# A change to a kernel

A Trainium2 kernel in raw Bass. Each change is traced through the code before it is run; then its result is given, and at the end why.

## The inputs

From the reference program:

~~~python
D_MODEL = 2048
BATCH = 1
SEQ = 256
DEPTH = 2
CHUNK = 64
N_MIXERS = 2
N_ATTN_LAYERS = (DEPTH + 1) // 2
N_GLA_LAYERS = DEPTH // 2
DIFF_HEAD_DIM = 128
DIFF_HEADS = D_MODEL // (2 * DIFF_HEAD_DIM)
Q_BLOCK = 128
GLA_HEADS = 4
GLA_KEY_DIM = D_MODEL // 2
GLA_VAL_DIM = D_MODEL
GLA_DK = GLA_KEY_DIM // GLA_HEADS
GLA_DV = GLA_VAL_DIM // GLA_HEADS
GLA_GATE_RANK = 16
GLA_GATE_TAU = 16.0
D_FF = 4 * D_MODEL
DN_ALPHA = (2.0 * DEPTH) ** 0.25
DN_BETA = (8.0 * DEPTH) ** -0.25
LN_EPS = 1e-5
RMS_EPS = 1e-6
kernel_name = "hybrid_diffattn_gla_deepnorm_encoder"
_drawn_inputs = setup_inputs
def setup_inputs(seed: int = 0) -> dict:
    key = jax.random.key(seed)
    ks = jax.random.split(key, 20)
    D = D_MODEL
    NA, NG = N_ATTN_LAYERS, N_GLA_LAYERS
    def nrm(k, shape, scale):
        return jax.random.normal(k, shape, jnp.float32) * scale
    x = nrm(ks[0], (BATCH, SEQ, D), 1.0)
    qk_cols = 4 * DIFF_HEADS * DIFF_HEAD_DIM
    v_cols = 2 * DIFF_HEADS * DIFF_HEAD_DIM
    attn_w_qkv = jnp.concatenate(
        [nrm(ks[1], (NA, D, qk_cols), D ** -0.5),
         nrm(ks[2], (NA, D, v_cols), D ** -0.5 * DN_BETA)], axis=-1)
    attn_w_o = nrm(ks[3], (NA, v_cols, D), v_cols ** -0.5 * DN_BETA)
    attn_lambda = nrm(ks[4], (NA, 4, DIFF_HEAD_DIM), 0.1)
    attn_subln = 1.0 + nrm(ks[5], (NA, 2 * DIFF_HEAD_DIM), 0.01)
    gla_w_in = jnp.concatenate(
        [nrm(ks[6], (NG, D, 2 * GLA_KEY_DIM), D ** -0.5),
         nrm(ks[7], (NG, D, GLA_VAL_DIM), D ** -0.5 * DN_BETA),
         nrm(ks[8], (NG, D, GLA_VAL_DIM), D ** -0.5),
         nrm(ks[9], (NG, D, GLA_GATE_RANK), D ** -0.5)], axis=-1)
    gla_w_gk2 = nrm(ks[10], (NG, GLA_GATE_RANK, GLA_KEY_DIM), GLA_GATE_RANK ** -0.5)
    gla_b_gk = nrm(ks[11], (NG, GLA_KEY_DIM), 0.01)
    gla_norm = 1.0 + nrm(ks[12], (NG, GLA_DV), 0.01)
    gla_w_o = nrm(ks[13], (NG, GLA_VAL_DIM, D), GLA_VAL_DIM ** -0.5 * DN_BETA)
    mlp_w1 = nrm(ks[14], (DEPTH, D, D_FF), D ** -0.5 * DN_BETA)
    mlp_w2 = nrm(ks[15], (DEPTH, D_FF, D), D_FF ** -0.5 * DN_BETA)
    ln_g = 1.0 + nrm(ks[16], (DEPTH, 2, D), 0.01)
    ln_b = nrm(ks[17], (DEPTH, 2, D), 0.01)
    return {"x": x,
            "attn_w_qkv": attn_w_qkv, "attn_w_o": attn_w_o,
            "attn_lambda": attn_lambda, "attn_subln": attn_subln,
            "gla_w_in": gla_w_in, "gla_w_gk2": gla_w_gk2, "gla_b_gk": gla_b_gk,
            "gla_norm": gla_norm, "gla_w_o": gla_w_o,
            "mlp_w1": mlp_w1, "mlp_w2": mlp_w2,
            "ln_g": ln_g, "ln_b": ln_b}
def setup_inputs(seed=0):
    import zlib
    import numpy as np
    out = dict(_drawn_inputs(seed))
    spreads = {}
    factors = {'attn_subln': 8.0, 'gla_b_gk': 8.0, 'gla_norm': 8.0, 'ln_g': 2.692, 'ln_b': 2.732}
    for name, (base, spread) in spreads.items():
        noise = np.random.default_rng([zlib.crc32(name.encode()), seed]).standard_normal(out[name].shape)
        drawn = base * np.exp(spread * noise) if base else spread * noise
        out[name] = __import__('jax').numpy.asarray(drawn.astype(out[name].dtype))
    for name, factor in factors.items():
        out[name] = (out[name] * factor).astype(out[name].dtype)
    return out
~~~

## The kernel

This version passes the check below. Parts that the changes do not touch are left out, as marked.

~~~python
import math
from contextlib import ExitStack
import concourse.bass as bass
from concourse import mybir
F32 = mybir.dt.float32
F32R = mybir.dt.float32r
ALU = mybir.AluOpType
ACT = mybir.ActivationFunctionType
P = 128
D = 2048
SEQ = 256
TB = SEQ // P
KT = D // P
COLS = 512
TILES = 4
KPT = KT // TILES
QUARTERS = D // COLS
DEPTH = 2
FF = 4 * D
CHUNKS = FF // D
# ... lines 21 to 32 left out
RANK = 16
TAU = 16.0
GLA_Q_SCALE = DK ** -0.5
# ... lines 36 to 59 stand in the diff
    ctx = ExitStack()
    with ctx:
        def sb(name, shape, dt=F32):
# ... lines 63 to 65 left out
        raw = sb("raw", [P, TILES, KPT, COLS])
        hi = sb("hi", [P, TILES, KPT, COLS], F32R)
        lo = sb("lo", [P, TILES, KPT, COLS], F32R)
        X = sb("X", [P, KT, 2, SEQ], F32R)
        res = sb("res", [P, TB, D])
# ... lines 71 to 73 left out
        F = nc.alloc_sbuf_tensor_at("F", [P, KT, 2, SEQ], F32R, offset=f_at)
# ... lines 75 to 83 left out
        ln_stats = sb("ln_stats", [P, TB, QUARTERS, 6])
# ... lines 85 to 137 left out
        ps = ctx.enter_context(nc.psum_tensor("ps", [P, 8, COLS], F32))
        x_loaded = [sem(f"x_loaded{q}") for q in range(QUARTERS)]
        raw_full = [sem(f"raw_full{j}") for j in range(TILES)]
# ... lines 141 to 148 left out
        hi_ready = sem("hi_ready")
        lo_ready = sem("lo_ready")
# ... lines 151 to 153 left out
        halves_added = sem("halves_added")
        res_added = sem("res_added")
        ln_dve = sem("ln_dve")
# ... lines 157 to 168 left out
        form_lo = sem("form_lo")
        w_summed = sem("w_summed")
# ... lines 171 to 225 left out
        w_2 = [mlp_w2[m].rearrange("(t p) n -> p t n", p=P) for m in range(DEPTH)]
        x_rows = x[0].rearrange("(t p) n -> p t n", p=P)
        out_rows = out[0].rearrange("(t p) n -> p t n", p=P)
        def blk(t):
            return slice(t * P, (t + 1) * P)
        def place(L, i):
            return (i % TB, i // TB) if L == 0 else (i // QUARTERS, i % QUARTERS)
        block = ctx.enter_context(nc.Block())
        @block.sync
        def _(sp):
            def load_group(g, w, col, row=0):
                for j in range(TILES):
# ... lines 238 to 252 stand in the diff
                for t in range(TB):
                    sp.dma_start(res[:, t, c], x_rows[:, t, c]).then_inc(x_loaded[q], 16)
                if q:
                    sp.dma_start(raw[:, q], w_qkv[:, KPT * q:KPT * (q + 1), 0:COLS]).then_inc(raw_full[q], 16)
            load_group(1, w_qkv, D)
            with sp.Fori(0, PAIRS - 1) as c:
                load_group(3 * c + 2, w_qkv, 2 * D + COLS * c)
                load_group(3 * c + 3, w_qkv, COLS * c + COLS)
                load_group(3 * c + 4, w_qkv, COLS * c + (D + COLS))
            load_group(3 * PAIRS - 1, w_qkv, 2 * D + COLS * (PAIRS - 1))
            with sp.Fori(0, QUARTERS) as q:
                load_group(q + G_WO, w_o, COLS * q)
            def load_mlp(m):
# ... lines 266 to 275 stand in the diff
            with sp.Fori(0, GLA_HEADS) as h:
                load_group(2 * h + G_VR, w_in, COLS * h + 2 * KEY)
                load_group(2 * h + (G_VR + 1), w_in, COLS * h + (2 * KEY + D))
            with sp.Fori(0, QUARTERS) as q:
                load_group(q + G_GWO, w_go, COLS * q)
            load_mlp(1)
            for i in range(TB * QUARTERS):
                t, q = place(4, i)
                c = slice(q * COLS, (q + 1) * COLS)
                sp.wait_ge(ln_quarter, 8 * 3 + i + 1)
                sp.dma_start(out_rows[:, t, c], res[:, t, c]).then_inc(out_stored, 16)
            sp.wait_ge(out_stored, 16 * TB * QUARTERS)
        @block.gpsimd
        def _(pool):
# ... lines 290 to 333 left out
            pool.wait_ge(w_used, 4 * (G_MLP[0] + STEP * (CHUNKS - 1) + 6))
# ... lines 335 to 378 left out
        def _(pe):
            def mm(o, w, m, start, stop):
                return pe.matmul(o, w, m, start=start, stop=stop)
            def rows_pass(g, t, acts, after=None):
                acc = ps[:, 4 * t, :]
                for j in range(TILES):
                    if t == 0:
                        pe.wait_ge(lo_ready, 4 * g + j + 1)
                    for k in range(KPT):
                        a = 4 * j + k
                        first, last = a == 0, a == KT - 1
                        mm(acc, acts[:, a, 0, blk(t)], hi[:, j, k, :], first, False)
                        mm(acc, acts[:, a, 0, blk(t)], lo[:, j, k, :], False, False)
                        m = mm(acc, acts[:, a, 1, blk(t)], hi[:, j, k, :], False, last)
                    if t == 1:
                        m.then_inc(w_used, 1)
                    elif j == TILES - 1:
                        m.then_inc(first_block_done, 1)
                    if after and (t, j) in after:
                        after[t, j]()
            def rows_late(g, acts, ready, bank_free, after=None):
                for t, tiles in ((0, (0, 1, 2)), (1, (0, 1, 2)), (0, (3,)), (1, (3,))):
                    for j in tiles:
# ... lines 402 to 406 left out
                        acc = ps[:, 4 * t, :]
# ... lines 408 to 444 left out
            def cols_by_block(g, L, after=None):
                turn = {(0, 1, 3): 4, (0, 3, 0): 5, (1, 0, 1): 6, (1, 1, 1): 7}
                for t in range(TB):
                    for j in range(TILES):
# ... lines 449 to 453 left out
                        for k in range(KPT):
                            a = 4 * j + k
                            for i in range(4):
                                acc = ps[:, i, :].rearrange("p (s t) -> p s t", s=2)
# ... lines 458 to 493 left out
            def scores(n, hp, c):
                pe.wait_ge(halves_added, 4 * c + 4)
# ... lines 496 to 507 left out
            def weigh_values(n, hp, c):
# ... lines 509 to 513 left out
                mm(o[:, SEQ:], mixedT[:, hp, blk(2)], v_rows[:, 1, col], False, True).then_inc(pv_done, 1)
# ... lines 515 to 524 left out
            def v_group(g, c):
                pe.wait_ge(halves_added, 4 * c + 2)
                rows_pass(g, 0, X, {(0, 1): lambda: scores(2 * c, 0, c)})
                pe.wait_ge(halves_added, 4 * c + 4)
# ... lines 529 to 550 left out
            def out_groups(g0, r0, n, acts):
                with pe.Fori(0, n) as q:
                    pe.wait_ge(res_added, 2 * q + (2 * r0 - 1))
                    rows_pass(q + g0, 0, acts)
                    pe.wait_ge(res_added, 2 * q + 2 * r0)
                    rows_pass(q + g0, 1, acts)
            def last_out_group(g, r, acts, L):
                pe.wait_ge(res_added, 2 * r - 1)
                rows_pass(g, 0, acts)
                pe.wait_ge(res_added, 2 * r)
                if L == 4:
                    rows_pass(g, 1, acts)
                    return
                rows_pass(g, 1, acts, {(1, 1): lambda: (turn_quarter(L, 0), turn_quarter(L, 1)),
# ... lines 565 to 579 stand in the diff
                def mm(o, w, m, first, last):
                    return pe.matmul(o, w, m, start=first, stop=last or not start, skip_group_check=not start)
                acc = ps[:, bank, :]
                pe.wait_ge(hi_ready, 4 * g + p + 1)
                for k in range(KPT):
                    a_hi, a_lo = stationary(k)
                    mm(acc, a_hi, hi[:, p % TILES, k, :], start and k == 0, False)
                    mm(acc, a_lo, hi[:, p % TILES, k, :], False, False)
                pe.wait_ge(lo_ready, 4 * g + p + 1)
                for k in range(KPT):
# ... lines 590 to 628 stand in the diff
                pe.wait_ge(res_added, 2 * r - 2)
                rows_pass(g, 0, F)
                pe.wait_ge(halves_added, 2 * n)
# ... lines 632 to 657 stand in the diff
            def gate_inputs():
                pe.wait_ge(x_lo, 24)
                pe.wait_ge(res_added, 2 * RES_GWO)
                z = ps[0:RANK, 4, :]
                for a in range(KT):
# ... lines 663 to 675 left out
            pe.wait_ge(res_added, 2 * RES_GWO - 1)
# ... lines 677 to 679 left out
            pe.wait_ge(halves_added, 2 * COLS_GLA + 2)
            cols_group(G_GLA + 2, 0, X)
            pe.wait_ge(halves_added, 2 * COLS_GLA + 4)
# ... lines 683 to 708 left out
            pe.wait_ge(halves_added, 2 * COLS_GLA + 6)
            rows_pass(G_VR, 0, X)
            pe.wait_ge(halves_added, 2 * COLS_GLA + 8)
# ... lines 712 to 726 left out
        def _(act):
            def split_hi(g, j, f=None):
                act.wait_ge(raw_full[j], 16 * (g if f is None else f) + 16)
                if not isinstance(g, int) or g:
                    act.wait_ge(w_used, 4 * g + j - 3)
                act.activation(hi[:, j], raw[:, j], ACT.Copy).then_inc(hi_ready, 1)
            def split_some(g, n, f=None):
                for j in range(n):
                    split_hi(g, j, f)
            def split_all(g, f=None):
                split_some(g, TILES, f)
# ... lines 738 to 757 left out
            for i in range(TB * QUARTERS):
                x_hi_quarter(0, i)
                if i == 1:
                    for k in range(KPT):
# ... lines 762 to 764 left out
                        else:
                            act.wait_ge(raw_full[0], 16)
                            act.activation(hi[:, 0, k], raw[:, 0, k], ACT.Copy).then_inc(hi_ready, 1)
# ... lines 768 to 833 left out
            split_hi(G_WO + 1, 0)
            o_hi_head(2 * c + 1, 1)
            for j in range(1, TILES):
                split_hi(G_WO + 1, j)
            with act.Fori(0, 2) as q:
                split_all(q + (G_WO + 2))
# ... lines 840 to 846 stand in the diff
                x_hi_quarter(L, 1)
                split_hi(g + 1, 2, f)
                x_hi_quarter(L, 2)
                x_hi_quarter(L, 3)
                split_hi(g + 1, 3, f)
# ... lines 852 to 862 stand in the diff
            def form_hi_of(f, at, count):
                act.wait_ge(form_summed, count)
                act.activation(forms[:, f, :, 0, :], form_raw[at], ACT.Copy).then_inc(form_hi, 1)
            def down_halves(g, n, e, k, u, first):
                act.wait_ge(w_used, 4 * g + 4)
                if not first:
# ... lines 869 to 874 left out
            def f_hi_of(e, k, fk):
                for s in range(2):
                    act.wait_ge(squared, k + (s + 1))
                    act.activation(F[:, fk + 2 * s:fk + 2 * s + 2, 0, :], hidden[e][:, 2 * s:2 * s + 2, :],
# ... lines 879 to 885 stand in the diff
                    split_hi(g + e + 1, 3, f + (e + 1))
                    f_hi_of(e % 2, k + 2 * e, 4 * e)
                    if e == 0:
                        form_hi_of(S3, 0, u + 1)
                    elif e == 1:
# ... lines 891 to 915 stand in the diff
                ch = CHUNKS - 1
# ... lines 917 to 927 stand in the diff
                                   ACT.Identity, bias=b_gk[:, i:i + 1])
            a.then_inc(gk_act, 1)
            act.wait_ge(gk_act, 1)
            act.activation(gk_tmp, gate, ACT.Abs).then_inc(gk_act, 1)
            act.wait_ge(gk_act, 2)
# ... lines 933 to 944 stand in the diff
                           to_last[:, :, 0::2, :], ACT.Exp, scale=1.0 / TAU).then_inc(decays_ready, 1)
            act.activation(Gf[:, :, G_R, CHUNK:P], to_last[:, :, 1, :], ACT.Exp, scale=1.0 / TAU
                           ).then_inc(decays_ready, 1)
            act.activation(chunk_decay[:, :, :],
                           cum.rearrange("p i (c t) -> p i c t", t=CHUNK)[:, :, 1:3, CHUNK - 1],
# ... lines 950 to 958 stand in the diff
                               ps[:, 5 + t, :].rearrange("p (e t) -> p e t", t=P), ACT.Copy).then_inc(go_hi, 1)
            def exp_r_block(h, t):
                act.wait_ge(*((first_block_done, 2 * h + (ROWS_VR + 2)) if t == 0
                              else (w_used, 8 * h + 4 * (G_VR + 2))))
                if t:
                    act.wait_ge(r_gated, 2 * h + t)
                act.activation(sig, ps[:, 4 * t, :], ACT.Exp, scale=-1.0).then_inc(exp_r, 1)
            def r_window(h, last=False):
# ... lines 967 to 1002 stand in the diff
        def _(dve):
            def split_lo(g, j):
                dve.wait_ge(hi_ready, 4 * g + j + 1)
                dve.tensor_tensor(lo[:, j], raw[:, j], hi[:, j].bitcast(F32), ALU.subtract).then_inc(lo_ready, 1)
            def split_some(g, n):
                for j in range(n):
                    split_lo(g, j)
            def split_all(g):
                split_some(g, TILES)
            def x_lo_quarter(L, i):
                t, q = place(L, i)
                dve.wait_ge(x_hi, 8 * L + i + 1)
                dve.tensor_tensor(X[:, 4 * q:4 * q + 4, 1, blk(t)],
                                  ps[:, LN_BANKS[i % 3], :].rearrange("p (b t) -> p b t", t=P),
                                  X[:, 4 * q:4 * q + 4, 0, blk(t)].bitcast(F32), ALU.subtract).then_inc(x_lo, 1)
            def add_residual(t, col, done):
                dve.wait_ge(*done)
                d = res[:, t, bass.ds(col, COLS)]
                dve.tensor_tensor(d, d, ps[:, 4 * t, :], ALU.add).then_inc(res_added, 1)
# ... lines 1022 to 1062 left out
            def o_lo_head(n, hp):
                dve.wait_ge(o_hi, n + 1)
                dve.tensor_tensor(F[:, bass.ds(2 * n, 2), 1, :],
                                  ps[:, 7 - 2 * hp, :].rearrange("p (e t) -> p e t", e=2),
                                  F[:, bass.ds(2 * n, 2), 0, :].bitcast(F32), ALU.subtract).then_inc(o_lo, 1)
            def add_halves(n, par, dst, scale=None):
                for s in range(2):
# ... lines 1070 to 1072 left out
                    if scale is None:
                        dve.tensor_tensor(dst[:, 2 * s:2 * s + 2, :], left, qk_half, ALU.add).then_inc(halves_added, 1)
                    else:
                        dve.scalar_tensor_tensor(out=dst[:, 2 * s:2 * s + 2, :], in0=left, scalar=scale, in1=qk_half,
                                                 op0=ALU.mult, op1=ALU.add).then_inc(halves_added, 1)
# ... lines 1078 to 1133 left out
            def out_window(g, q, r, rows, with_stats, static=False, late=False, split=0):
                if late:
                    for j in range(split, TILES - 1):
                        split_lo(g + 1, j)
                add_residual(0, COLS * q, (first_block_done, rows + 1))
                if with_stats:
                    stats_of(0, q, r, static)
                if late:
                    split_lo(g + 1, 3)
                else:
                    split_all(g + 1)
                add_residual(1, COLS * q, (w_used, 4 * g + 4))
                if with_stats:
                    stats_of(1, q, r, static)
            LN_STEPS = 2 * QUARTERS + TB * (1 + QUARTERS)
            def ln_start(L, t):
                at = ln_at(L, t)
# ... lines 1151 to 1156 left out
            def centre(L, t, q):
                c = slice(q * COLS, (q + 1) * COLS)
                dve.scalar_tensor_tensor(out=res[:, t, c], in0=res[:, t, c], scalar=ln_mean_var[:, t, 0:1],
                                         in1=ln_gb[:, 0, c], op0=ALU.subtract, op1=ALU.mult).then_inc(ln_dve, 1)
            def scale(L, t, q):
# ... lines 1162 to 1164 left out
                dve.wait_ge(ln_dve, ln_at(L, t) + 2 + q)
# ... lines 1166 to 1169 left out
            def ln_window(g, r, rows, L):
                q = QUARTERS - 1
                add_residual(0, COLS * q, (first_block_done, rows + 1))
                stats_of(0, q, r, True)
                ln_start(L, 0)
                for f, i in ((centre, 0), (centre, 1), (scale, 0), (centre, 2), (scale, 1), (centre, 3), (scale, 2),
                             (scale, 3)):
                    f(L, 0, i)
                if L < 4:
                    x_lo_quarter(L, 0)
                    x_lo_quarter(L, 1)
                    split_lo(g + 1, 0)
                    x_lo_quarter(L, 2)
                add_residual(1, COLS * q, (w_used, 4 * g + 4))
                stats_of(1, q, r, True)
                ln_start(L, 1)
                for i in range(QUARTERS):
                    centre(L, 1, i)
                    scale(L, 1, i)
                    if L < 4:
                        x_lo_quarter(L, 3 + i)
                        if i > 1:
                            split_lo(g + 1, i - 1)
                if L < 4:
                    x_lo_quarter(L, 7)
                    split_lo(g + 1, 3)
# ... lines 1196 to 1200 left out
            def quarter_lo(g, p, j):
                dve.wait_ge(hi_ready, 4 * g + p + 1)
                dve.tensor_tensor(lo[:, p % TILES], raw[:, j], hi[:, p % TILES].bitcast(F32), ALU.subtract
                                  ).then_inc(lo_ready, 2 if p == PRODUCTS - 1 else 1)
            def w_sum(j, k):
                dve.tensor_tensor(raw[:, j], raw[:, j], raw[:, k], ALU.add).then_inc(w_summed, 1)
            def form_lo_of(f, at, count):
                dve.wait_ge(form_hi, count)
                dve.tensor_tensor(forms[:, f, :, 1, :], form_raw[at], forms[:, f, :, 0, :].bitcast(F32), ALU.subtract
                                  ).then_inc(form_lo, 1)
            def add_part(t, col, bank, used, op=ALU.add):
                dve.wait_ge(w_used, used)
                d = res[:, t, col * COLS:(col + 1) * COLS]
                dve.tensor_tensor(d, d, ps[:, bank, :], op).then_inc(res_added, 1)
            def add_halves(copied, e):
                for s in range(2):
                    dve.wait_ge(half_copied, 2 * copied + (s + 1))
                    h = hidden[e][:, 2 * s:2 * s + 2, :]
                    dve.tensor_tensor(h, ps[:, 4 * e + 2 * s:4 * e + 2 * s + 2, 0:SEQ], h, ALU.add
                                      ).then_inc(halves_added, 1)
            def square(n, e):
                for s in range(2):
                    dve.wait_ge(halves_added, 2 * n + (s + 1))
# ... lines 1224 to 1226 left out
            def f_lo_of(e, k, fk):
                for s in range(2):
                    dve.wait_ge(f_hi, k + (s + 1))
# ... lines 1230 to 1238 stand in the diff
                    add_halves(n + e, e % 2)
                    square(n + e, e % 2)
                    if e == 0:
                        dve.wait_ge(squared, k + 2)
                        dve.tensor_tensor(form_raw[0], a[:, :, blk(0)], a[:, :, blk(1)], ALU.subtract
# ... lines 1244 to 1253 left out
                    if e == 0:
                        form_lo_of(S3, 0, u + 1)
                    elif e == 1:
                        form_lo_of(S1, 1, u + 2)
                        dve.wait_ge(form_lo, u + 2)
                        dve.tensor_tensor(form_raw[1], form_raw[0], b[:, :, blk(0)], ALU.add
# ... lines 1260 to 1286 stand in the diff
                split_lo(g + 6, 1)
# ... lines 1288 to 1318 stand in the diff
            dve.wait_ge(z_half_copied, 1)
            dve.tensor_tensor(zT[0:RANK, :], ps[0:RANK, 4, 0:SEQ], z_half[0:RANK, :], ALU.add).then_inc(zT_ready, 1)
            split_lo(G_GLA + 1, 2)
            dve.wait_ge(gk_act, 4)
            dve.scalar_tensor_tensor(out=gate, in0=gate, scalar=0.0, in1=gk_tmp, op0=ALU.min, op1=ALU.subtract
# ... lines 1324 to 1332 left out
            dve.tensor_tensor(to_last, cc[:, :, 0:3, CHUNK - 1:CHUNK].to_broadcast([P, GLA_HEADS * DKT, 3, CHUNK]),
                              cc[:, :, 0:3, :], ALU.subtract).then_inc(to_last_ready, 1)
            def gla_q(u):
# ... lines 1336 to 1338 left out
                for s in range(2):
                    dve.wait_ge(half_copied, 2 * n + s + 1)
                    b = 4 * (u % 2) + 2 * s
                    dve.tensor_tensor(gla_qk[:, s], ps[:, b:b + 2, 0:SEQ], gla_half[:, s], ALU.add
                                      ).then_inc(halves_added, 1)
                dve.wait_ge(decays_ready, 1)
                for s in range(2):
                    dve.wait_ge(halves_added, 2 * n + s + 1)
# ... lines 1347 to 1349 left out
            def gla_k_sums(u):
# ... lines 1351 to 1354 left out
                for s in range(2):
                    dve.wait_ge(half_copied, 2 * n + s + 1)
                    b = 4 * (u % 2) + 2 * s
                    dve.tensor_tensor(gla_qk[:, s], ps[:, b:b + 2, 0:SEQ], gla_half[:, s], ALU.add
                                      ).then_inc(halves_added, 1)
            def gla_k(u):
                n = COLS_GLA + 2 + u
                dve.wait_ge(decays_ready, 5)
                for s in range(2):
                    h = 2 * u + s
                    step = 8 * h
                    dve.wait_ge(halves_added, 2 * n + s + 1)
# ... lines 1367 to 1467 left out
~~~

## The check

Each version is built for the chip and then run in the instruction-level simulator with its race detector on. The run must end, and the outputs must be finite and agree with the reference within bounds. A version can fail by a data race, a semaphore race, a deadlock, NaN or inf, wrong values, a read of memory that it has not written, or a refusal by the build. The simulator fills memory that was never written with NaN and refuses most reads of bytes that still belong to an earlier tile.

## Change 1, to the kernel above

~~~diff
--- before.py
+++ after.py
@@ -36,24 +36,28 @@
 ALPHA = (2.0 * DEPTH) ** 0.25
 LN_EPS = 1e-5
 RMS_EPS = 1e-6
-STEP = 9
+STEP = 10
+MLP_STEPS = STEP * CHUNKS - 1
 G_WO = 3 * PAIRS
 G_MLP = [G_WO + QUARTERS, 0]
-G_GLA = G_MLP[0] + STEP * CHUNKS
+G_GLA = G_MLP[0] + MLP_STEPS
 G_VR = G_GLA + 4
 G_GWO = G_VR + 2 * GLA_HEADS
 G_MLP[1] = G_GWO + QUARTERS
 COLS_MLP = [2 * PAIRS, 2 * PAIRS + 4 * CHUNKS + 4]
 COLS_GLA = 2 * PAIRS + 4 * CHUNKS
-RES_MLP = [QUARTERS, 2 * QUARTERS + 6 * CHUNKS]
-RES_GWO = QUARTERS + 6 * CHUNKS
+RES_MLP = [QUARTERS, 2 * QUARTERS + 8 * CHUNKS - 2]
+RES_GWO = QUARTERS + 8 * CHUNKS - 2
 ROWS_WO = PAIRS
 ROWS_MLP = [ROWS_WO + QUARTERS, 0]
-ROWS_VR = ROWS_MLP[0] + 2 * CHUNKS
+ROWS_VR = ROWS_MLP[0] + 2
 ROWS_GWO = ROWS_VR + 2 * GLA_HEADS
 ROWS_MLP[1] = ROWS_GWO + QUARTERS
 S1, S2, S3, S4 = range(4)
 PRODUCTS = 7
+FORMED = [0, 4 * CHUNKS]
+SUMMED = [0, 8 * CHUNKS - 4]
+UNITS = [0, 2 * CHUNKS - 1]
 LN_BANKS = (5, 6, 7)
 def build(nc, x, attn_w_qkv, attn_w_o, attn_lambda, attn_subln, gla_w_in, gla_w_gk2, gla_b_gk,
           gla_norm, gla_w_o, mlp_w1, mlp_w2, ln_g, ln_b, out):
@@ -238,15 +242,15 @@
                     sp.wait_ge(lo_ready, 4 * g + j - 3)
                     sp.dma_start(raw[:, j], w[:, bass.ds(row + KPT * j, KPT), bass.ds(col, COLS)]
                                  ).then_inc(raw_full[j], 16)
-            def load_quarters(g, w, row):
+            def load_quarters(g, w, row, q):
                 for j, (k, n) in enumerate(((0, 0), (0, 1), (1, 1), (1, 0))):
                     sp.wait_ge(lo_ready, 4 * g + j - 3)
-                    sp.dma_start(raw[:, j], w[:, bass.ds(row + KPT * k, KPT), n * COLS:(n + 1) * COLS]
+                    sp.dma_start(raw[:, j], w[:, bass.ds(row + KPT * k, KPT), (q + n) * COLS:(q + n + 1) * COLS]
                                  ).then_inc(raw_full[j], 16)
-            def load_rest(g, w, row):
+            def load_rest(g, w, row, q):
                 for j, (n, k) in enumerate(((0, 2), (0, 3), (1, 2), (1, 3))):
                     sp.wait_ge(lo_ready, 4 * g - (3, 3, 2, 0)[j])
-                    sp.dma_start(raw[:, j], w[:, bass.ds(row + KPT * k, KPT), n * COLS:(n + 1) * COLS]
+                    sp.dma_start(raw[:, j], w[:, bass.ds(row + KPT * k, KPT), (q + n) * COLS:(q + n + 1) * COLS]
                                  ).then_inc(raw_full[j], 16)
             for q in range(QUARTERS):
                 c = slice(q * COLS, (q + 1) * COLS)
@@ -266,10 +270,14 @@
                 for ch in range(CHUNKS):
                     with sp.Fori(0, QUARTERS) as q:
                         load_group(STEP * ch + q + G_MLP[m], w_1[m], D * ch + COLS * q)
-                    load_quarters(STEP * ch + (G_MLP[m] + 4), w_2[m], KT * ch)
-                    load_rest(STEP * ch + (G_MLP[m] + 6), w_2[m], KT * ch)
-                    with sp.Fori(2, QUARTERS) as q:
-                        load_group(STEP * ch + q + (G_MLP[m] + 5), w_2[m], COLS * q, KT * ch)
+                    load_quarters(STEP * ch + (G_MLP[m] + 4), w_2[m], KT * ch, 0)
+                    load_rest(STEP * ch + (G_MLP[m] + 6), w_2[m], KT * ch, 0)
+                    if ch < CHUNKS - 1:
+                        load_quarters(STEP * ch + (G_MLP[m] + 7), w_2[m], KT * ch, 2)
+                        load_rest(STEP * ch + (G_MLP[m] + 9), w_2[m], KT * ch, 2)
+                    else:
+                        with sp.Fori(2, QUARTERS) as q:
+                            load_group(STEP * ch + q + (G_MLP[m] + 5), w_2[m], COLS * q, KT * ch)
             load_mlp(0)
             with sp.Fori(0, 4) as q:
                 load_group(q + G_GLA, w_in, COLS * q)
@@ -565,15 +573,15 @@
                                        (1, 2): lambda: turn_quarter(L, 2), (1, 3): lambda: turn_quarter(L, 3)})
             out_groups(G_WO + 1, 1, QUARTERS - 2, F)
             last_out_group(G_WO + 3, 3, F, 1)
-            def up_pair(m, L, g, n, r, first):
-                pe.wait_ge(res_added, 2 * r - 1)
+            def up_pair(m, L, g, n, low, high, first):
+                pe.wait_ge(res_added, low)
                 pe.wait_ge(halves_added, 2 * n - 2)
                 if first:
                     cols_by_block(g, L)
                     pe.wait_ge(x_lo, 8 * L + 8)
                 else:
                     cols_group(g, 0, X)
-                pe.wait_ge(res_added, 2 * r)
+                pe.wait_ge(res_added, high)
                 pe.wait_ge(halves_added, 2 * n)
                 cols_group(g + 1, 1, X)
             def product(g, p, bank, stationary, start, stop):
@@ -590,39 +598,42 @@
                     a_hi, a_lo = stationary(k)
                     m = mm(acc, a_hi, lo[:, p % TILES, k, :], False, stop and k == KPT - 1)
                 m.then_inc(w_used, 2 if p == PRODUCTS - 1 else 1)
-            def first_pair(m, ch, g, n, r):
+            def fast_pair(m, ch, g, n, b, reads):
                 def plain(k0, t):
                     return lambda k: (F[:, k0 + k, 0, blk(t)], F[:, k0 + k, 1, blk(t)])
                 def form(f):
                     return lambda k: (forms[:, f, k, 0, :], forms[:, f, k, 1, :])
-                u = 4 * ch + 4 * CHUNKS * m
-                pe.wait_ge(halves_added, 2 * n - 2)
+                pe.wait_ge(halves_added, 2 * n - 2 if b == 0 else 2 * n)
                 pe.wait_ge(f_lo, 8 * ch + (32 * m + 4))
-                product(g, 0, 0, plain(0, 0), True, True)
-                pe.wait_ge(form_lo, u + 4)
-                product(g, 1, 1, form(S1), True, True)
-                pe.wait_ge(res_added, 2 * r + 1)
-                product(g, 2, 0, form(S2), False, True)
-                product(g, 3, 3, plain(KPT, 0), True, True)
-                pe.wait_ge(res_added, 2 * r + 3)
-                product(g, 4, 0, form(S3), False, True)
-                pe.wait_ge(res_added, 2 * r + 2)
-                product(g, 5, 1, form(S4), False, True)
-                pe.wait_ge(res_added, 2 * r + 4)
-                product(g, 6, 0, plain(KPT, 1), False, True)
+                product(g, 0, b, plain(0, 0), True, True)
+                pe.wait_ge(form_lo, 4 * ch + (FORMED[m] + 4))
+                product(g, 1, b + 1, form(S1), True, True)
+                pe.wait_ge(res_added, reads + 1)
+                product(g, 2, b, form(S2), False, True)
+                product(g, 3, b + 3, plain(KPT, 0), True, True)
+                pe.wait_ge(res_added, reads + 2)
+                product(g, 4, b, form(S3), False, True)
+                pe.wait_ge(res_added, reads + 3)
+                product(g, 5, b + 1, form(S4), False, True)
+                pe.wait_ge(res_added, reads + 4)
+                product(g, 6, b, plain(KPT, 1), False, True)
                 for p, (c, j) in enumerate(((0, 2), (0, 3), (1, 2), (1, 3))):
-                    pe.wait_ge(lo_ready, 4 * g + 8 + p + 1)
+                    pe.wait_ge(hi_ready, 4 * g + 8 + p + 1)
                     pe.wait_ge(f_lo, 8 * ch + (32 * m + 2 * j + 2))
                     for t in range(TB):
-                        acc = ps[:, ((3, 0), (1, 2))[c][t], :]
+                        acc = ps[:, b + ((3, 0), (1, 2))[c][t], :]
                         for k in range(KPT):
                             a = 4 * j + k
                             first = c == 1 and t == 1 and p == 2 and k == 0
                             pe.matmul(acc, F[:, a, 0, blk(t)], hi[:, p, k, :], start=first, stop=True,
                                       skip_group_check=not first)
-                            pe.matmul(acc, F[:, a, 0, blk(t)], lo[:, p, k, :], start=False, stop=True,
+                            pe.matmul(acc, F[:, a, 1, blk(t)], hi[:, p, k, :], start=False, stop=True,
                                       skip_group_check=True)
-                            e = pe.matmul(acc, F[:, a, 1, blk(t)], hi[:, p, k, :], start=False, stop=True,
+                    pe.wait_ge(lo_ready, 4 * g + 8 + p + 1)
+                    for t in range(TB):
+                        acc = ps[:, b + ((3, 0), (1, 2))[c][t], :]
+                        for k in range(KPT):
+                            e = pe.matmul(acc, F[:, 4 * j + k, 0, blk(t)], lo[:, p, k, :], start=False, stop=True,
                                           skip_group_check=True)
                     e.then_inc(w_used, 1)
             def third_group(g, n, r):
@@ -632,26 +643,21 @@
                 rows_pass(g, 1, F)
             def mlp(m, L):
                 g0, n0, r0 = G_MLP[m], COLS_MLP[m], RES_MLP[m]
-                up_pair(m, L, g0, n0, r0, True)
-                up_pair(m, L, g0 + 2, n0 + 2, r0, False)
-                first_pair(m, 0, g0 + 4, n0 + 4, r0)
-                third_group(g0 + 7, n0 + 4, r0 + 4)
-                out_groups(g0 + 8, r0 + 5, 1, F)
+                up_pair(m, L, g0, n0, 2 * r0 - 1, 2 * r0, True)
+                up_pair(m, L, g0 + 2, n0 + 2, 2 * r0, 2 * r0, False)
+                fast_pair(m, 0, g0 + 4, n0 + 4, 0, 2 * r0)
+                fast_pair(m, 0, g0 + 7, n0 + 4, 4, 2 * r0 + 6)
                 with pe.Fori(1, CHUNKS - 1) as ch:
-                    g, n, r = STEP * ch + g0, 4 * ch + n0, 6 * ch + r0
                     with pe.Fori(0, 2) as p:
-                        up_pair(m, L, STEP * ch + 2 * p + g0, 4 * ch + 2 * p + n0, r, False)
-                    first_pair(m, ch, STEP * ch + (g0 + 4), 4 * ch + (n0 + 4), r)
-                    third_group(STEP * ch + (g0 + 7), 4 * ch + (n0 + 4), 6 * ch + (r0 + 4))
-                    pe.wait_ge(res_added, 12 * ch + (2 * r0 + 9))
-                    rows_pass(STEP * ch + (g0 + 8), 0, F)
-                    pe.wait_ge(res_added, 12 * ch + (2 * r0 + 10))
-                    rows_pass(STEP * ch + (g0 + 8), 1, F)
+                        up_pair(m, L, STEP * ch + 2 * p + g0, 4 * ch + 2 * p + n0, 16 * ch + (2 * r0 - 4),
+                                16 * ch + 2 * r0, False)
+                    fast_pair(m, ch, STEP * ch + (g0 + 4), 4 * ch + (n0 + 4), 0, 16 * ch + 2 * r0)
+                    fast_pair(m, ch, STEP * ch + (g0 + 7), 4 * ch + (n0 + 4), 4, 16 * ch + (2 * r0 + 6))
                 ch = CHUNKS - 1
-                g, n, r = g0 + STEP * ch, n0 + 4 * ch, r0 + 6 * ch
+                g, n, r = g0 + STEP * ch, n0 + 4 * ch, r0 + 8 * ch
                 with pe.Fori(0, 2) as p:
-                    up_pair(m, L, 2 * p + g, 2 * p + n, r, False)
-                first_pair(m, ch, g + 4, n + 4, r)
+                    up_pair(m, L, 2 * p + g, 2 * p + n, 2 * r - 4, 2 * r, False)
+                fast_pair(m, ch, g + 4, n + 4, 0, 2 * r)
                 third_group(g + 7, n + 4, r + 4)
                 last_out_group(g + 8, r + 5, F, L + 1)
             mlp(0, 1)
@@ -840,7 +846,7 @@
             def ln_window(g, L):
                 if L == 4:
                     return
-                f = g + 1 if L == 1 else g + (1 - CHUNKS)
+                f = g + 1 if L == 1 else g + (1 - UNITS[1])
                 split_hi(g + 1, 0, f)
                 split_hi(g + 1, 1, f)
                 x_hi_quarter(L, 0)
@@ -852,11 +858,11 @@
                 for i in range(QUARTERS, TB * QUARTERS):
                     x_hi_quarter(L, i)
             ln_window(G_WO + 3, 1)
-            def quarter_hi(g, p, j, f, u):
+            def quarter_hi(g, p, j, f, w):
                 if p in (0, 3, 5):
                     act.wait_ge(raw_full[j], 16 * f + 16)
                 else:
-                    act.wait_ge(w_summed, u + {1: 1, 2: 3, 4: 2, 6: 4}[p])
+                    act.wait_ge(w_summed, w + {1: 1, 2: 3, 4: 2, 6: 4}[p])
                 act.wait_ge(w_used, 4 * g + p - 3)
                 act.activation(hi[:, p % TILES], raw[:, j], ACT.Copy
                                ).then_inc(hi_ready, 2 if p == PRODUCTS - 1 else 1)
@@ -879,7 +885,8 @@
                                    ACT.Copy).then_inc(f_hi, 1)
             def chunk(m, ch, g, f, n, first, last):
                 k = 8 * ch + 32 * m
-                u = 4 * ch + 4 * CHUNKS * m
+                u = 4 * ch + FORMED[m]
+                w = 8 * ch + SUMMED[m]
                 for e in range(3):
                     split_some(g + e + 1, 3, f + (e + 1))
                     down_halves(g + e, n + e, e % 2, k + 2 * e, u + 3 if e == 2 else None, first and e < 2)
@@ -891,25 +898,24 @@
                         form_hi_of(S1, 1, u + 2)
                         form_hi_of(S2, 0, u + 3)
                         form_hi_of(S4, 1, u + 4)
-                quarter_hi(g + 4, 0, 0, f + 4, u)
-                quarter_hi(g + 4, 1, 0, f + 4, u)
-                quarter_hi(g + 4, 2, 0, f + 4, u)
-                quarter_hi(g + 4, 3, 3, f + 4, u)
-                quarter_hi(g + 4, 4, 1, f + 4, u)
-                quarter_hi(g + 4, 5, 2, f + 4, u)
-                quarter_hi(g + 4, 6, 3, f + 4, u)
+                for p, j in ((0, 0), (1, 0), (2, 0), (3, 3), (4, 1), (5, 2), (6, 3)):
+                    quarter_hi(g + 4, p, j, f + 4, w)
                 down_halves(g + 3, n + 3, 1, k + 6, u + 4, False)
                 split_some(g + 6, 2, f + 5)
                 f_hi_of(1, k + 6, 12)
                 split_hi(g + 6, 2, f + 5)
                 split_hi(g + 6, 3, f + 5)
-                split_all(g + 7, f + 6)
-                split_all(g + 8, f + 7)
-                if not last:
-                    split_all(g + 9, f + 8)
+                if last:
+                    split_all(g + 7, f + 6)
+                    split_all(g + 8, f + 7)
+                else:
+                    for p, j in ((0, 0), (1, 0), (2, 0), (3, 3), (4, 1), (5, 2), (6, 3)):
+                        quarter_hi(g + 7, p, j, f + 6, w + 4)
+                    split_all(g + 9, f + 7)
+                    split_all(g + 10, f + 8)
             def mlp(m, L):
                 g0, n0 = G_MLP[m], COLS_MLP[m]
-                f0 = g0 - CHUNKS * m
+                f0 = g0 - UNITS[m]
                 chunk(m, 0, g0, f0, n0, m == 0, False)
                 with act.Fori(1, CHUNKS - 1) as ch:
                     chunk(m, ch, STEP * ch + g0, 2 * QUARTERS * ch + f0, 4 * ch + n0, False, False)
@@ -917,11 +923,11 @@
                 chunk(m, ch, g0 + STEP * ch, f0 + 2 * QUARTERS * ch, n0 + 4 * ch, False, True)
                 ln_window(g0 + STEP * ch + 8, L + 1)
             mlp(0, 1)
-            split_hi(G_GLA + 1, 0, G_GLA + 1 - CHUNKS)
-            split_hi(G_GLA + 1, 1, G_GLA + 1 - CHUNKS)
+            split_hi(G_GLA + 1, 0, G_GLA + 1 - UNITS[1])
+            split_hi(G_GLA + 1, 1, G_GLA + 1 - UNITS[1])
             act.wait_ge(z_done, 1)
             act.activation(z_half[0:RANK, :], ps[0:RANK, 4, SEQ:], ACT.Copy).then_inc(z_half_copied, 1)
-            split_hi(G_GLA + 1, 2, G_GLA + 1 - CHUNKS)
+            split_hi(G_GLA + 1, 2, G_GLA + 1 - UNITS[1])
             act.wait_ge(gk_done, 1)
             for i in range(KEY // P):
                 a = act.activation(gate[:, i, :], ps[:, 4 + i // 2, (i % 2) * SEQ:(i % 2 + 1) * SEQ],
@@ -933,12 +939,12 @@
             act.activation(gk_tmp, gk_tmp, ACT.Exp, scale=-1.0).then_inc(gk_act, 1)
             act.wait_ge(gk_act, 3)
             act.activation(gk_tmp, gk_tmp, ACT.Ln, bias=1.0).then_inc(gk_act, 1)
-            split_hi(G_GLA + 1, 3, G_GLA + 1 - CHUNKS)
+            split_hi(G_GLA + 1, 3, G_GLA + 1 - UNITS[1])
             act.wait_ge(scanned, 8)
             Gf = G[:, :, :, :, :].rearrange("p h e k t -> p (h e) k t")
             act.activation(Gf[:, :, G_QD, :], cum, ACT.Exp, scale=1.0 / TAU).then_inc(decays_ready, 1)
             copy_halves(G_GLA, COLS_GLA, 0, gla_half)
-            split_some(G_GLA + 2, 3, G_GLA + 2 - CHUNKS)
+            split_some(G_GLA + 2, 3, G_GLA + 2 - UNITS[1])
             act.activation(Gf[:, :, G_KI, :], cum, ACT.Exp, scale=-1.0 / TAU).then_inc(decays_ready, 1)
             act.wait_ge(to_last_ready, 1)
             act.activation(Gf[:, :, G_D, :].rearrange("p i (b c t) -> p i b c t", b=2, c=2)[:, :, :, 0, :],
@@ -950,9 +956,9 @@
                            ACT.Exp, scale=1.0 / TAU).then_inc(decays_ready, 1)
             for u in range(1, 4):
                 if u > 1:
-                    split_some(G_GLA + 1 + u, 3, G_GLA + 1 + u - CHUNKS)
+                    split_some(G_GLA + 1 + u, 3, G_GLA + 1 + u - UNITS[1])
                 copy_halves(G_GLA + u, COLS_GLA + u, u % 2, gla_half)
-                split_hi(G_GLA + 1 + u, 3, G_GLA + 1 + u - CHUNKS)
+                split_hi(G_GLA + 1 + u, 3, G_GLA + 1 + u - UNITS[1])
             def o_hi_gla(h, t):
                 act.wait_ge(go_turned, 2 * h + t + 1)
                 act.activation(F[:, bass.ds(4 * h, 4), 0, blk(t)],
@@ -967,36 +973,36 @@
                 act.wait_ge(pairs_done, h + 1)
                 act.activation(pairT, ps[:, 1, 0:384], ACT.Copy).then_inc(pairs_copied, 1)
                 exp_r_block(h, 0)
-                split_hi(2 * h + (G_VR + 2), 0, 2 * h + (G_VR + 2 - CHUNKS))
+                split_hi(2 * h + (G_VR + 2), 0, 2 * h + (G_VR + 2 - UNITS[1]))
                 act.wait_ge(go_done, h + 1)
                 for t in range(TB):
                     act.activation(gla_o[:, t, :], ps[:, 2 + t, :], ACT.Square,
                                    accum_out=sq_sum[:, 0, t:t + 1]).then_inc(gsq_done, 1)
-                split_hi(2 * h + (G_VR + 2), 1, 2 * h + (G_VR + 2 - CHUNKS))
-                split_hi(2 * h + (G_VR + 2), 2, 2 * h + (G_VR + 2 - CHUNKS))
+                split_hi(2 * h + (G_VR + 2), 1, 2 * h + (G_VR + 2 - UNITS[1]))
+                split_hi(2 * h + (G_VR + 2), 2, 2 * h + (G_VR + 2 - UNITS[1]))
                 if last:
                     exp_r_block(h, 1)
-                split_hi(2 * h + (G_VR + 2), 3, 2 * h + (G_VR + 2 - CHUNKS))
+                split_hi(2 * h + (G_VR + 2), 3, 2 * h + (G_VR + 2 - UNITS[1]))
                 if not last:
                     exp_r_block(h, 1)
             act.wait_ge(key_step, 8 * GLA_HEADS)
             copy_v(0, (first_block_done, ROWS_VR + 1), gla_v[:, 0, :])
-            split_all(G_VR + 1, G_VR + 1 - CHUNKS)
+            split_all(G_VR + 1, G_VR + 1 - UNITS[1])
             copy_v(1, (w_used, 4 * G_VR + 4), gla_v[:, 1, :])
             with act.Fori(0, GLA_HEADS - 1) as h:
                 r_window(h)
                 o_hi_gla(h, 0)
                 o_hi_gla(h, 1)
                 copy_v(0, (first_block_done, 2 * h + (ROWS_VR + 3)), gla_v[:, 0, :])
-                split_all(2 * h + (G_VR + 3), 2 * h + (G_VR + 3 - CHUNKS))
+                split_all(2 * h + (G_VR + 3), 2 * h + (G_VR + 3 - UNITS[1]))
                 copy_v(1, (w_used, 8 * h + 4 * (G_VR + 3)), gla_v[:, 1, :])
             h = GLA_HEADS - 1
             r_window(h, True)
             o_hi_gla(h, 0)
             o_hi_gla(h, 1)
-            split_all(G_GWO + 1, G_GWO + 1 - CHUNKS)
+            split_all(G_GWO + 1, G_GWO + 1 - UNITS[1])
             with act.Fori(0, 2) as q:
-                split_all(q + (G_GWO + 2), q + (G_GWO + 2 - CHUNKS))
+                split_all(q + (G_GWO + 2), q + (G_GWO + 2 - UNITS[1]))
             ln_window(G_GWO + 3, 3)
             mlp(1, 3)
         @block.vector
@@ -1230,9 +1236,39 @@
                     dve.tensor_tensor(F[:, fk + 2 * s:fk + 2 * s + 2, 1, :], hidden[e][:, 2 * s:2 * s + 2, :],
                                       F[:, fk + 2 * s:fk + 2 * s + 2, 0, :].bitcast(F32), ALU.subtract
                                       ).then_inc(f_lo, 1)
+            def quarter_sums(s, f, between=None):
+                quarter_lo(s, 0, 0)
+                dve.wait_ge(raw_full[1], 16 * f + 16)
+                w_sum(0, 1)
+                dve.wait_ge(raw_full[2], 16 * f + 16)
+                w_sum(1, 2)
+                quarter_lo(s, 1, 0)
+                w_sum(0, 2)
+                if between:
+                    between()
+                quarter_lo(s, 2, 0)
+            def fast_adds(s, reads, b, q):
+                add_part(0, q, b, 4 * s + 1)
+                quarter_lo(s, 3, 3)
+                w_sum(3, 0)
+                add_part(0, q + 1, b, 4 * s + 3, ALU.subtract)
+                quarter_lo(s, 4, 1)
+                add_part(1, q + 1, b + 1, 4 * s + 2)
+                quarter_lo(s, 5, 2)
+                dve.wait_ge(res_added, reads + 3)
+                add_part(1, q + 1, b, 4 * s + 5, ALU.subtract)
+                quarter_lo(s, 6, 3)
+            def first_adds(s, reads, b, q):
+                dve.wait_ge(res_added, reads + 4)
+                add_part(0, q, b + 3, 4 * s + 10)
+                add_part(1, q, b, 4 * s + 10)
+            def second_adds(s, reads, b, q):
+                dve.wait_ge(res_added, reads)
+                add_part(0, q + 1, b + 1, 4 * s + 12)
+                add_part(1, q + 1, b + 2, 4 * s + 12)
             def chunk(m, ch, g, f, n, r, w, first, last):
                 k = 8 * ch + 32 * m
-                u = 4 * ch + 4 * CHUNKS * m
+                u = 4 * ch + FORMED[m]
                 a, b = hidden
                 for e in range(3):
                     split_some(g + e + 1, 3)
@@ -1260,27 +1296,10 @@
                                           ).then_inc(form_summed, 1)
                         form_lo_of(S2, 0, u + 3)
                         form_lo_of(S4, 1, u + 4)
-                s = g + 4
-                quarter_lo(s, 0, 0)
-                dve.wait_ge(raw_full[1], 16 * f + 80)
-                w_sum(0, 1)
-                dve.wait_ge(raw_full[2], 16 * f + 80)
-                w_sum(1, 2)
-                quarter_lo(s, 1, 0)
-                w_sum(0, 2)
-                quarter_lo(s, 2, 0)
-                quarter_lo(s, 3, 3)
+                quarter_sums(g + 4, f + 4)
                 if first:
                     dve.wait_ge(res_scaled, 16 * (m + 1))
-                add_part(0, 0, 0, 4 * s + 1)
-                w_sum(3, 0)
-                quarter_lo(s, 4, 1)
-                add_part(1, 1, 1, 4 * s + 2)
-                add_part(0, 1, 0, 4 * s + 3, ALU.subtract)
-                quarter_lo(s, 5, 2)
-                quarter_lo(s, 6, 3)
-                dve.wait_ge(res_added, 2 * r + 2)
-                add_part(1, 1, 0, 4 * s + 5, ALU.subtract)
+                fast_adds(g + 4, 2 * r, 0, 0)
                 add_halves(n + 3, 1)
                 split_lo(g + 6, 0)
                 square(n + 3, 1)
@@ -1288,31 +1307,40 @@
                 f_lo_of(1, k + 6, 12)
                 split_lo(g + 6, 2)
                 split_lo(g + 6, 3)
+                if not last:
+                    quarter_sums(g + 7, f + 6, lambda: first_adds(g + 4, 2 * r, 0, 0))
+                    fast_adds(g + 7, 2 * r + 6, 4, 2)
+                    split_lo(g + 9, 0)
+                    second_adds(g + 4, 2 * r + 10, 0, 0)
+                    split_lo(g + 9, 1)
+                    split_lo(g + 9, 2)
+                    split_lo(g + 9, 3)
+                    split_lo(g + 10, 0)
+                    first_adds(g + 7, 2 * r + 10, 4, 2)
+                    split_lo(g + 10, 1)
+                    split_lo(g + 10, 2)
+                    second_adds(g + 7, 2 * r + 14, 4, 2)
+                    split_lo(g + 10, 3)
+                    return
                 split_lo(g + 7, 0)
-                dve.wait_ge(res_added, 2 * r + 4)
-                add_part(0, 0, 3, 4 * s + 10)
-                add_part(1, 0, 0, 4 * s + 10)
+                first_adds(g + 4, 2 * r, 0, 0)
                 split_lo(g + 7, 1)
                 split_lo(g + 7, 2)
-                add_part(0, 1, 1, 4 * s + 12)
-                add_part(1, 1, 2, 4 * s + 12)
-                if last:
-                    for t, q, at in ((0, 0, 5), (1, 0, 6), (0, 1, 7), (1, 1, 8)):
-                        dve.wait_ge(res_added, 2 * r + at)
-                        dve.bn_stats(ln_stats[:, t, q, :], res[:, t, q * COLS:(q + 1) * COLS]).then_inc(ln_dve, 1)
+                second_adds(g + 4, 2 * r + 4, 0, 0)
+                for t, q, at in ((0, 0, 5), (1, 0, 6), (0, 1, 7), (1, 1, 8)):
+                    dve.wait_ge(res_added, 2 * r + at)
+                    dve.bn_stats(ln_stats[:, t, q, :], res[:, t, q * COLS:(q + 1) * COLS]).then_inc(ln_dve, 1)
                 split_lo(g + 7, 3)
-                out_window(g + 7, 2, r + 4, w, last, True)
-                if not last:
-                    out_window(g + 8, 3, r + 5, w + 1, False)
+                out_window(g + 7, 2, r + 4, w, True, True)
             def mlp(m, L):
                 g0, n0, r0, w0 = G_MLP[m], COLS_MLP[m], RES_MLP[m], ROWS_MLP[m]
-                f0 = g0 - CHUNKS * m
+                f0 = g0 - UNITS[m]
                 chunk(m, 0, g0, f0, n0, r0, w0, True, False)
                 with dve.Fori(1, CHUNKS - 1) as ch:
-                    chunk(m, ch, STEP * ch + g0, 2 * QUARTERS * ch + f0, 4 * ch + n0, 6 * ch + r0, 2 * ch + w0, False, False)
+                    chunk(m, ch, STEP * ch + g0, 2 * QUARTERS * ch + f0, 4 * ch + n0, 8 * ch + r0, w0, False, False)
                 ch = CHUNKS - 1
-                chunk(m, ch, g0 + STEP * ch, f0 + 2 * QUARTERS * ch, n0 + 4 * ch, r0 + 6 * ch, w0 + 2 * ch, False, True)
-                ln_window(g0 + STEP * ch + 8, r0 + 6 * ch + 5, w0 + 2 * ch + 1, L + 1)
+                chunk(m, ch, g0 + STEP * ch, f0 + 2 * QUARTERS * ch, n0 + 4 * ch, r0 + 8 * ch, w0, False, True)
+                ln_window(g0 + STEP * ch + 8, r0 + 8 * ch + 5, w0 + 1, L + 1)
             mlp(0, 1)
             split_lo(G_GLA + 1, 0)
             split_lo(G_GLA + 1, 1)
~~~

### Trace

**Step 1. Hunks in order.**
- Constants: STEP 9→10, new MLP_STEPS, G_GLA, RES_MLP, RES_GWO, ROWS_VR, FORMED, SUMMED, UNITS.
- sync: `load_quarters` and `load_rest` take a column quarter `q`; all chunks but the last load two fast pairs (quarters 0–1 and 2–3) into `raw`.
- PE: `up_pair` takes `low` and `high`; `first_pair` becomes `fast_pair` with bank base `b` (0 or 4) and `reads`; the rest pieces do their hi matmuls before their lo matmuls; the `mlp` driver changes.
- ACT: `quarter_hi` counts `w_summed` from `w`; `chunk` gains a second set of seven products; the GLA raw offsets change from CHUNKS to UNITS[1].
- DVE: new `quarter_sums`, `fast_adds`, `first_adds`, `second_adds`; a two-pair path when `not last`; res_added steps 16 per chunk.

**Step 2. Constants.** With CHUNKS = 4, a non-last chunk has 4 up groups plus two pairs of 3 groups, so 10. The last has 4 + 3 + 2 = 9. The total 39 equals `STEP * CHUNKS - 1`. Raw loads stay at 8 per chunk, 32 in all, so g runs ahead of f by 7 after mlp 0, which is UNITS[1] = 2·4 − 1. `w_sum` runs 8, 8, 8, 4 = 28 = SUMMED[1]. For res_added, three chunks give 16 each; the last gives 8 plus two windows of 2, so 12. The sum 60 equals 2·(8·4 − 2). The constants agree.

**Step 3. Can a load overwrite `raw` too soon?** For a pair at s, lo_ready reaches 4s+1, 2, 3 (products 0–2), 4s+4 (raw[3]), 4s+5 (raw[1]), 4s+6 (raw[2]), 4s+8 (raw[3]). `load_rest` at s+2 waits for 4s+5, 4s+5, 4s+6, 4s+8. The last reader of raw[0] is `w_sum(3, 0)`, placed before `quarter_lo(s, 4, 1)`, whose increment gives 4s+5. The second `load_quarters` at g+7 waits for 4(g+6)+j+1, which is `split_lo(g + 6, j)`. The slots line up for both pairs.

**Step 4. hi and lo reuse.** `quarter_hi(g + 7, 0, ...)` waits for w_used 4(g+7)−3 = 4(g+6)+1, the first rest piece of pair one. `e.then_inc(w_used, 1)` now sits on the last lo matmul, after every hi matmul of that piece. TensorE matmuls complete in program order, as the Trainium skill's TensorE page states, so this increment covers both buffers.

**Step 5. Do the two pairs overlap in PSUM?** Pair one uses banks 0–3, pair two banks 4–7. The last up group also used 4–7; `pe.wait_ge(halves_added, 2 * n - 2 if b == 0 else 2 * n)` waits for its final DVE reads when b = 4. In a pair, the only fresh start in the rest phase is bank b+2, on c = 1, t = 1. Banks b+3, b and b+1 continue sums already there. The bank sharing holds up to this point.

**Step 6. PE waits inside a pair.** With R = `reads`, `fast_adds` makes four adds:
- R+1: (0,q) from bank b, after w_used 4s+1.
- R+2: (0,q+1) from bank b, after 4s+3.
- R+3: (1,q+1) from bank b+1, after 4s+2.
- R+4: (1,q+1) from bank b, after 4s+5.

PE waits R+1 before product 2, R+2 before product 4, R+3 before product 5, R+4 before product 6. Each add needs only an earlier product: R+4 needs product 4, and product 6 follows it. The DVE wait `reads + 3` before its fourth add is met by its own third. There is no cycle within one pair.

**Step 7. Does the whole DVE order meet its own res_added waits?** Take mlp 0, chunk 0. RES_MLP[0] = 4, so r = 4, and the count starts at 2r = 8 from four w_o windows of two adds each. The old last-chunk code agrees: `bn_stats` waits 2r+5 for the fifth add. The DVE order, with the count afterwards:
- `fast_adds(g + 4, 2 * r, 0, 0)`: four adds, 12.
- `quarter_sums(g + 7, ...)` calls `first_adds(g + 4, 2 * r, 0, 0)`, which waits for 2r+4 = 12. Met; two adds, 14.
- `fast_adds(g + 7, 2 * r + 6, 4, 2)`: its inner wait is 2r+9 = 17, met after three adds; four adds, 18.
- `second_adds(g + 4, 2 * r + 10, 0, 0)`: waits for 18. Met; two adds, 20.
- `first_adds(g + 7, 2 * r + 10, 4, 2)`: the function starts with `dve.wait_ge(res_added, reads + 4)`, so it waits for 2r+14 = 22.

The count at that wait is 20. The next two increments that would take it to 22 are the `add_part` calls behind that very wait, on the same DVE stream.

**Step 8. Could another increment supply the missing two?** The printed increments of res_added are in `add_residual` and `add_part`, both DVE instructions. DVE is blocked, so nothing later in its stream can issue. An extra incrementer elsewhere would also break the exact bookkeeping: the per-chunk total is 4+2+4+2+2+2 = 16, which is the driver's `16 * ch`. The next chunk's `low` of `16 * ch + (2 * r0 - 4)` is exactly 2r+12 = 20, the count after pair one is drained. Likewise `second_adds(g + 7, 2 * r + 14, ...)` expects 22 only after this call's two adds. The base is therefore right, and the wait asks for its own result.

**Step 9. Is this point reached?** Before it DVE needs `split_lo(g + 9, 0..3)` and `split_lo(g + 10, 0)`. ACT runs `split_all(g + 9, f + 7)` on the rest load, then `split_all(g + 10, f + 8)`. The latter's first piece waits for w_used 4(g+9)+1, the first rest piece of pair two, which needs hi and lo of that piece, `f_lo` and the products before it. Neither needs the blocked adds. DVE arrives and stops. PE may begin chunk 1's first up group, since `low` is 20, but its `high` is 24 and never comes.

**Step 10. Remaining places.** The last chunk calls `second_adds(g + 4, 2 * r + 4, 0, 0)` with the count at 2r+6, and `third_group` waits for 2(r+4)−2 = 2r+6; both would be satisfied. The ACT offsets UNITS[1] match step 2. The left-out bodies of `cols_group` and `down_halves` cannot be checked, and do not bear on the blocked wait.

**Step 11. Weighing.** No race or illegal operand showed up before chunk 0's second pair. The certain fault, on every schedule, is the DVE wait for 2r+14 when only 2r+12 adds precede it. The forecast is that the run stops in the first MLP chunk, with DVE waiting on res_added and PE, ACT and sync stalling behind it.

Verdict before the run: it deadlocks (chance of passing: 3 in 100).

### Result

The version deadlocked.

~~~text
DeadlockException: Deadlock detected!
simulate(): machine quiescent with 37 timeline(s) still parked — deadlock:
  core 0 I-1138: parked on SemWait { wait: SyncWait { sync_type: semaphore, id: 120, ant_name: Some("w_used"), wait_mode: sem_ge_imm, wait_value: Some(208), wait_reg: None }, receive_overhead_ns: 8 }
  core 0 I-12084: parked on SemWait { wait: SyncWait { sync_type: semaphore, id: 124, ant_name: Some("res_added"), wait_mode: sem_ge_imm, wait_value: Some(22), wait_reg: None }, receive_overhead_ns: 11 }
  core 0 I-14012: parked on SemWait { wait: SyncWait { sync_type: semaphore, id: 119, ant_name: Some("lo_ready"), wait_mode: sem_ge_reg, wait_value: None, wait_reg: Some("SP_tmp_328") }, receive_overhead_ns: 0 }
  core 0 I-3725: parked on SemWait { wait: SyncWait { sync_type: semaphore, id: 119, ant_name: Some("lo_ready"), wait_mode: sem_ge_reg, wait_value: None, wait_reg: Some("PE_tmp_3705") }, receive_overhead_ns: 29 }
  core 0 I-3738: parked on Dev
~~~

## Trying a fix

Step 7 found it: I-12084, parked on res_added 22, is `first_adds(g + 7, 2 * r + 10, 4, 2)` at r = 4 with 20 counted. The message is cut after I-3738. The repair passes pair two's own base, `2 * r + 6`, as `fast_adds` does; other calls hold.

~~~diff
--- before.py
+++ after.py
@@ -1317,5 +1317,5 @@
                     split_lo(g + 9, 3)
                     split_lo(g + 10, 0)
-                    first_adds(g + 7, 2 * r + 10, 4, 2)
+                    first_adds(g + 7, 2 * r + 6, 4, 2)
                     split_lo(g + 10, 1)
                     split_lo(g + 10, 2)
~~~

The wait becomes 2r+10, the end of pair two's four fast adds, which cover the earlier add to (0, 2). The count there is 2r+12, so DVE goes on, reaches 2r+14 for `second_adds` and ends at 2r+16, the next chunk's `high`. Bank releases and totals agree. The remaining risk is a second fault after chunk 0, perhaps in `cols_group` or `down_halves`, which are left out; success is more likely. Chance of passing: 85 in 100.

The patched version passed the check.

The check passes, so the run confirms that this wait was the stall and that nothing behind it fails; the patched version was not run on a chip. The patch cures the fault and gives up no overlap or part of the change. The new wait for 2r+10 repeats the one that opens `second_adds(g + 4, 2 * r + 10, 0, 0)`, so it adds no order. The printed code shows no other place to mend.

## Why change 1 failed

The deciding rule is that a stream cannot pass a wait whose missing increments only that stream issues, and issues after the wait. Before the change each chunk had one fast pair, and its adds waited on DVE for `res_added` only at counts that DVE had already issued, such as `dve.wait_ge(res_added, 2 * r + 4)` after four adds. A chip would hang too (not run); the Trainium skill's page on debugging hangs lists unsatisfiable semaphore waits as a cause.

The trace in hindsight. The trace reached the real cause. Step 7 decided it, and step 8 excluded another source among the printed lines. The message does not print the count reached, so the starting count of 8 rests on the code. PE is parked on `lo_ready`, so it likely halts inside the up group, before the `high` wait that step 9 names.

Steps 5 and 9 rest partly on left-out bodies of `cols_group` and `down_halves`, for the up-group banks and for what PE could begin. The message bears out that DVE reached the wait, as step 9 says; it says nothing of the banks in step 5. The patched version bears out that the rest of the change, including the constants of step 2, meets the check.

To carry over. When one engine both increments a counting semaphore and waits on it, and its steps are interleaved anew, run the count down that engine's issue order and compare each wait's base plus its built-in offset with the count reached there, together with what other engines can still add.
